# A change to a kernel

A Trainium2 kernel in raw Bass. Each change is traced through the code before it is run; then its result is given, and at the end why.

## The inputs

From the reference program:

~~~python
D_MODEL = 1024
BATCH = 1
SEQ = 2048
DEPTH = 1
DEC_BATCH = 1
DEC_SEQ = 32
PAST_LEN = 1024
CHUNK = 64
MIX_WIDTH = D_MODEL
SB_WIDTH = MIX_WIDTH // 2
SB_HEAD_DIM = 64
SB_HEADS = SB_WIDTH // SB_HEAD_DIM
POOL_WIDTH = MIX_WIDTH - SB_WIDTH
POOL_WINDOWS = (2, 4, 8, 16)
POOL_GROUPS = len(POOL_WINDOWS)
POOL_GC = POOL_WIDTH // POOL_GROUPS
POOL_HIST = max(POOL_WINDOWS) - 1
IN_WIDTH = 3 * SB_WIDTH + POOL_WIDTH
D_FF = -(-8 * D_MODEL // (3 * 256)) * 256
Q_BLOCK = 128
ALPHA = (2 * DEPTH) ** 0.25
BETA = (8 * DEPTH) ** -0.25
LN_EPS = 1e-5
kernel_name = "stickbreak_pool_hybrid_stream_step"
_drawn_inputs = setup_inputs
def setup_inputs(seed: int = 0) -> dict:
    key = jax.random.key(seed)
    ks = jax.random.split(key, 16)
    f32 = jnp.float32
    nrm = lambda k_, s: jax.random.normal(k_, s, f32)
    col_scale = jnp.concatenate([jnp.ones((2 * SB_WIDTH,), f32), jnp.full((SB_WIDTH,), BETA, f32),
                                 jnp.ones((POOL_WIDTH,), f32)])
    return {
        "x_prompt": nrm(ks[0], (BATCH, SEQ, D_MODEL)),
        "x_sample": nrm(ks[1], (DEC_BATCH, DEC_SEQ, D_MODEL)),
        "cache_k": nrm(ks[2], (DEC_BATCH, PAST_LEN, SB_HEADS, SB_HEAD_DIM)),
        "cache_v": nrm(ks[3], (DEC_BATCH, PAST_LEN, SB_HEADS, SB_HEAD_DIM)) * BETA,
        "state_pool": nrm(ks[4], (DEC_BATCH, POOL_HIST, POOL_WIDTH)),
        "w_in": nrm(ks[5], (D_MODEL, IN_WIDTH)) * (D_MODEL ** -0.5) * col_scale[None, :],
        "pool_w": nrm(ks[6], (POOL_GROUPS, POOL_GC, POOL_GC)) * (POOL_GC ** -0.5),
        "pool_scale": 1.0 + 0.02 * nrm(ks[7], (POOL_WIDTH,)),
        "w_out": nrm(ks[8], (MIX_WIDTH, D_MODEL)) * (MIX_WIDTH ** -0.5) * BETA,
        "ln1_g": 1.0 + 0.02 * nrm(ks[9], (D_MODEL,)),
        "ln1_b": 0.02 * nrm(ks[10], (D_MODEL,)),
        "w_gate": nrm(ks[11], (D_MODEL, D_FF)) * (D_MODEL ** -0.5),
        "w_up": nrm(ks[12], (D_MODEL, D_FF)) * (D_MODEL ** -0.5) * BETA,
        "w_down": nrm(ks[13], (D_FF, D_MODEL)) * (D_FF ** -0.5) * BETA,
        "ln2_g": 1.0 + 0.02 * nrm(ks[14], (D_MODEL,)),
        "ln2_b": 0.02 * nrm(ks[15], (D_MODEL,)),
    }
def setup_inputs(seed=0):
    import zlib
    import numpy as np
    out = dict(_drawn_inputs(seed))
    spreads = {}
    factors = {'cache_k': 20.968,
     'pool_scale': 22.05,
     'ln1_g': 2.813,
     'ln1_b': 2.873,
     'ln2_g': 8.238,
     'ln2_b': 8.231,
     'cache_v': 4.312}
    for name, (base, spread) in spreads.items():
        noise = np.random.default_rng([zlib.crc32(name.encode()), seed]).standard_normal(out[name].shape)
        drawn = base * np.exp(spread * noise) if base else spread * noise
        out[name] = __import__('jax').numpy.asarray(drawn.astype(out[name].dtype))
    for name, factor in factors.items():
        out[name] = (out[name] * factor).astype(out[name].dtype)
    return out
~~~

## The kernel

This version passes the check below. Parts that the changes do not touch are left out, as marked.

~~~python
from collections import namedtuple
from contextlib import ExitStack, contextmanager
import concourse.bass as bass
from concourse import mybir
F32 = mybir.dt.float32
F32R = mybir.dt.float32r
ALU = mybir.AluOpType
ACT = mybir.ActivationFunctionType
P = 128
D = 1024
KD = D // P
SEQ = 2048
DEC = 32
TOK = SEQ + DEC
# ... lines 15 to 18 left out
HEADS = 8
# ... lines 20 to 29 left out
TB = 416
NB = TOK // TB
BLOCKS = 4
BT = 4
BW = BT * P
# ... lines 35 to 51 left out
ITEMS = list_items()
N = len(ITEMS)
BASE = [next(n for n in range(N) if ITEMS[n].block == b) for b in range(BLOCKS)] + [N]
def r32(ap):
    return ap.bitcast(F32)
def build(nc, x_prompt, x_sample, cache_k, cache_v, state_pool, w_in, pool_w, pool_scale, w_out,
          ln1_g, ln1_b, w_gate, w_up, w_down, ln2_g, ln2_b,
          y_prompt, y_sample, k_prompt, v_prompt, pool_prompt, k_sample, v_sample, pool_sample):
    xp = x_prompt.rearrange("a t d -> (a t) d")
    xs = x_sample.rearrange("a t d -> (a t) d")
    ck = cache_k.rearrange("a t h d -> (a t) (h d)")
    cv = cache_v.rearrange("a t h d -> (a t) (h d)")
    sp = state_pool.rearrange("a t c -> (a t) c")
# ... lines 65 to 73 left out
    kT_d = nc.dram_tensor("kT_scratch", [2, SBW, TOK], F32R).ap()
    kcT_d = nc.dram_tensor("kcT_scratch", [2, SBW, PAST], F32R).ap()
    mixT_d = nc.dram_tensor("mixT_scratch", [2, D, TOK], F32R).ap()
    vp_d = nc.dram_tensor("v_scratch", [HEADS, PT, P, 2 * HD], F32R).ap()
    vs_d = nc.dram_tensor("v_sample_scratch", [HEADS, DEC, 2 * HD], F32R).ap()
    vc_d = nc.dram_tensor("v_cache_scratch", [HEADS, CT, P, 2 * HD], F32R).ap()
    top = ExitStack()
    used = []
    def sem(n):
        used.append(nc.alloc_semaphore(name=n))
        return used[-1]
# ... lines 85 to 96 left out
    def sb(ctx, n, shape, dt=F32):
        return ctx.enter_context(nc.sbuf_tensor(n, shape, dt))
    with top:
        passed = nc.alloc_semaphore(name="passed")
        bank = [top.enter_context(nc.psum_tensor(f"bank{i}", [P, 512], F32)) for i in range(8)]
# ... lines 102 to 117 left out
    filled, made, cast = sem("c_filled"), sem("c_made"), sem("c_cast")
# ... lines 119 to 139 left out
def transpose_inputs(nc, sem, sb, passed, bank, ident, xp, xs, ck, cv, xT, kcT_d, vc_d):
    NX, NK = 4, 2
# ... lines 142 to 145 left out
        x_loaded = [sem(f"x_loaded{u}") for u in range(NX)]
        vin = [sb(mem, f"vin{u}", [P, SBW]) for u in range(NK)]
        vparts = [sb(mem, f"vparts{u}", [P, HEADS, 2, HD], F32R) for u in range(NK)]
        k_loaded = [sem(f"kc_loaded{u}") for u in range(NK)]
# ... lines 150 to 165 left out
                def load_x(t, u, times, rows):
                    sp.wait_ge(turned, t - NX + 1 + PRIME)
                    sp.sem_inc(passed, 1)
                    if rows == P:
                        sp.dma_start(xin[u][:], xp[bass.ds(t * P, P), :]).then_inc(x_loaded[u], 16)
                    else:
                        sp.dma_start(xin[u][0:DEC, :], xs).then_inc(x_loaded[u], 16)
# ... lines 173 to 184 left out
                def turn_x(t, u, times, rows):
                    pe.wait_ge(x_loaded[u], 16 * times + 16)
                    pe.wait_ge(lo_done, t - 1 + PRIME)
                    for k in range(KD):
                        m = pe.transpose(bank[2 * (u % 2) + k // 4][:, (k % 4) * P:(k % 4) * P + rows],
                                         xin[u][0:rows, k * P:(k + 1) * P], ident[0:rows, 0:rows])
                    m.then_inc(turned, 1)
# ... lines 192 to 260 left out
def project(nc, ctx, sem, sb, passed, bank, ident, xT, w_in, sp_in, pool_w, pool_scale,
# ... lines 262 to 276 left out
    pw = [sb(ctx, f"pw_{n}", [P, 4, P], F32R) for n in ("hi", "lo")]
# ... lines 278 to 292 left out
        sem(n) for n in ("d_done", "d_hi", "d_lo", "pooled_done", "pooled_out", "pooled_hi", "pooled_lo"))
# ... lines 294 to 303 left out
    U = 4 * NB
# ... lines 305 to 307 left out
        lo, hi = b * TB, (b + 1) * TB
# ... lines 309 to 311 left out
    with nc.Block() as block:
# ... lines 313 to 539 left out
        def _(dve):
# ... lines 541 to 595 left out
            for j in range(U + 1):
# ... lines 597 to 604 left out
                if j < U:
# ... lines 606 to 610 left out
                    src = here
                    for lv in range(c + 1):
# ... lines 613 to 615 left out
                        src = dst
# ... lines 617 to 626 left out
                if b == 1 and c > 0 or j == U:
                    done = c if j < U else 4
                    dve.wait_ge(hist_turned, done + 1)
                    if done > 1:
                        dve.wait_ge(stored, st_before("u", done - 1))
                    dve.tensor_copy(tails[:, 0, :], bank[6][:, 0:P]).then_inc(hist_done, 1)
                    dve.tensor_copy(tails[0:DEC, 1, :], bank[6][0:DEC, P:2 * P]).then_inc(hist_done, 1)
def stream(nc, ctx, sem, sb, passed, bank, ident, ident_r, mask_r, maskd_r, eps_t, qT_d, kT_d, kcT_d, vp_d, vs_d, vc_d,
           mixT_d, xp, xs, w_out, ln1_g, ln1_b, w_gate, w_up, w_down, ln2_g, ln2_b, yp, ys):
# ... lines 636 to 642 stand in the diff
    ROOM = 67744
    x1T = [sb(ctx, f"x1T{j}", [P, KD, XW], F32R) for j in range(2)]
    acc = [sb(ctx, f"acc{u}", [P, BT, D]) for u in range(2)]
    acc_s = sb(ctx, "acc_s", [P, D])
    gain, bias = sb(ctx, "gain", [P, D]), sb(ctx, "bias", [P, D])
    stats, mv = sb(ctx, "stats", [P, BT + 1, 2, 6]), sb(ctx, "mv", [P, BT + 1, 2])
    lnv, rstd = sb(ctx, "lnv", [P, BT + 1]), sb(ctx, "rstd", [P, BT + 1])
    zero_t, zero_r = sb(ctx, "zero_t", [P, 1]), sb(ctx, "zero_r", [P, P], F32R)
    def twice(n, dims):
        lo = sb(ctx, n, [P, *dims], F32R)
# ... lines 653 to 676 left out
    k_st = [piece(f"k_st{u}", (2, BW)) for u in range(RK)]
    v_st = [piece(f"v_st{u}", (BT, P)) for u in range(RK)]
    q_st = [piece(f"q_st{u}", (BW,)) for u in range(2)]
# ... lines 680 to 685 left out
    mixT = [piece(f"mixT{j}", (KD, XW)) for j in range(2)]
    wo = []
    for u in range(2):
        hi, lo = piece(f"wo_hi{u}", (KD, QW)), piece(f"wo_lo{u}", (KD, QW))
        wo.append([hi, lo, again(f"wo_raw{u}", (KD, QW), F32)])
    k_loaded, v_loaded = ([sem(f"{n}_loaded{u}") for u in range(RK)] for n in ("k", "v"))
    q_loaded = [sem(f"q_loaded{u}") for u in range(2)]
    q_zeroed, z_parts, av_parts = sem("q_zeroed"), sem("z_parts"), sem("av_parts")
    z_done, beta_done, rest_done, left_done, carry_done, a_done, turn_done, aT_hi, aT_lo, av_done = (
        sem(f"a_{n}") for n in ("z", "beta", "rest", "left", "carry", "a", "turn", "aT_hi", "aT_lo", "av"))
    o_moved, o_sum, o_hi_done, o_lo_done, o_stored = (
        sem(f"o_{n}") for n in ("moved", "sum", "hi", "lo", "stored"))
# ... lines 698 to 705 stand in the diff
    g_hi, g_lo, d_hi, d_lo = (sem(n) for n in ("g_hi", "g_lo", "d_hi", "d_lo"))
    gate_up, sig, silu, prod, h_hi, h_lo, down, summed = (
        sem(f"f_{n}") for n in ("gate_up", "sig", "silu", "prod", "h_hi", "h_lo", "down", "sum"))
    y_stored, filled = sem("y_stored"), sem("filled")
    GU_BANK, D_BANK, Z_BANK, T_BANK, O_BANK = 0, 2, 4, 6, 7
    z_ring = {b: [4, 5, 0, 1] if b == 0 else [4, 5] for b in range(BLOCKS)}
    t_ring = {b: [6, 2, 3] if b == 0 else [6] for b in range(BLOCKS)}
    z_at, z_prev, t_at, t_prev = [], [], [], []
    z_user, t_user = {}, {}
    for n, it in enumerate(ITEMS):
# ... lines 716 to 733 left out
    for n, it in enumerate(ITEMS):
        if n == it.macro:
# ... lines 736 to 738 left out
            if it.first:
                last = max(m for m in range(N) if ITEMS[m].group == it.group)
# ... lines 741 to 749 left out
        it = ITEMS[u]
# ... lines 751 to 754 left out
        it = ITEMS[u]
# ... lines 756 to 760 left out
    A_STEPS = [BASE[b + 1] - BASE[b] + DRAIN for b in range(BLOCKS)]
    def tiles_of(b):
        return BT + (b == BLOCKS - 1)
    def tile(b, t):
        return acc_s[:, :] if t == BT else acc[b % 2][:, t, :]
    def rows_of(t):
# ... lines 767 to 779 stand in the diff
    def ln_index(which, b):
        return LN.index((which, b))
    SLOTS = 264
    due = {}
    def spread(ticks, first, end):
        for i, tick in enumerate(ticks):
            due.setdefault(first + i * (end - first) // len(ticks), []).append(tick)
    def attention_ticks(b):
# ... lines 788 to 802 stand in the diff
        return bank[(GU_BANK if n == 0 else Z_BANK) + g]
    d_before = [2 * PAIRS * sum(tiles_of(a) for a in range(b)) for b in range(BLOCKS + 1)]
    def downs_done(b, p):
        return d_before[b] + 2 * tiles_of(b) * (p + 1)
    with nc.Block() as block:
        @block.sync
        def _(sp):
            def load_k(j):
                ld = k_loads[j]
                it, slot = ITEMS[macro_of_k[j]], k_st[ld.slot]
                if ld.parts_before is not None:
                    sp.wait_ge(z_parts, ld.parts_before)
                elif ld.freed_by is not None:
                    sp.wait_ge(z_done, ld.freed_by + 1)
                rows = slice(ld.head * HD, ld.head * HD + HD)
                for half in range(2):
                    s = slice(half * HD, half * HD + HD)
                    if not it.sample:
                        src = kT_d[:, rows, it.chunk * BW:(it.chunk + 1) * BW]
                    elif it.chunk < 2:
                        src = kcT_d[:, rows, it.chunk * BW:(it.chunk + 1) * BW]
                    else:
                        src = kT_d[:, rows, SEQ:TOK]
# ... lines 826 to 828 left out
            def load_v(j):
                ld = v_loads[j]
# ... lines 831 to 841 left out
            def load_q(j):
# ... lines 843 to 848 left out
                for half in range(2):
# ... lines 850 to 854 left out
                    else:
                        for h in range(4):
                            at0 = h * P + h * DEC
                            row = (ld.head + h) * HD
                            sp.dma_start(r32(slot[s, at0:at0 + DEC]), r32(qT_d[half, row:row + HD, SEQ:TOK]))\
                              .then_inc(q_loaded[ld.slot], 16)
            def store_o(g):
                it = ITEMS[group_last[g]]
                sp.wait_ge(o_lo_done, g + 1)
                for j, part in enumerate((o_hi, o_lo)):
                    if it.sample:
                        dst = mixT_d[j, it.head * HD:(it.head + 4) * HD, SEQ:TOK].rearrange("(h d) t -> d h t", h=4)
                        src = part[:, 0:4 * DEC].rearrange("d (h t) -> d h t", h=4)
                    else:
                        dst = mixT_d[j, it.head * HD:(it.head + 1) * HD, it.block * BW:(it.block + 1) * BW]
                        src = part[:, :]
                    sp.dma_start(r32(dst), r32(src)).then_inc(o_stored, 16)
# ... lines 872 to 875 left out
            loads_at = {}
            for loads, macros, lag, f in ((q_loads, macro_of_q, 1, load_q), (k_loads, macro_of_k, 1, load_k),
                                          (v_loads, macro_of_v, AT_V + 1, load_v)):
                for j, ld in enumerate(loads):
# ... lines 880 to 889 stand in the diff
            def load_parameters(which, b):
                i = ln_index(which, b)
                if i:
# ... lines 893 to 898 stand in the diff
                sp.dma_start(wo[c % 2][2][:], w_out.rearrange("(k p) n -> p k n", p=P)[:, :, c * QW:(c + 1) * QW])\
                  .then_inc(wo_loaded[c % 2], 16)
            def mixing(b, m):
                nt = tiles_of(b)
# ... lines 903 to 927 stand in the diff
            def load_gate(L):
                P0, e, g = L // 4, L // 2 % 2, L % 2
# ... lines 930 to 942 left out
            def store_y(b, t):
                sp.wait_ge(shifted, ln_tiles[ln_index(2, b)] + t + 1)
                dst = ys if t == BT else yp[b * BW + t * P:b * BW + (t + 1) * P, :]
                sp.dma_start(dst, tile(b, t)[rows_of(t), :]).then_inc(y_stored, 16)
# ... lines 947 to 954 left out
            for b in range(BLOCKS):
                for p in range(PAIRS):
                    pair = PAIRS * b + p
                    more = pair + 1 < PAIRS * BLOCKS
# ... lines 959 to 966 left out
                    if p:
                        for d in range(2 * tiles_of(b)):
                            background(next(slot))
                    for i in range(4):
                        if i == 0:
                            load_down(b, p)
                        background(next(slot))
                    for i in range(4):
                        if i == 0 and more:
                            load_gate(4 * pair + 5)
                        background(next(slot))
# ... lines 978 to 984 stand in the diff
                    for d in range(2 * BT):
                        background(next(slot))
            load_parameters(2, BLOCKS - 1)
            for t in range(BT + 1):
                store_y(BLOCKS - 1, t)
            sp.wait_ge(y_stored, 16 * (BT * BLOCKS + 1))
# ... lines 991 to 1022 stand in the diff
                if t_prev[u] is not None:
                    pe.wait_ge(aT_lo, t_prev[u] + 1)
                if it.sample:
# ... lines 1026 to 1034 left out
            def values(u):
# ... lines 1036 to 1041 left out
                if u == it.macro and not it.sample:
                    pe.wait_ge(v_loaded[held[0].slot], held[0].done)
                if it.sample:
                    if opens_group(u):
                        pe.matmul(out[:, 0:P], ident_r[:], zero_r[:], start=True, stop=True)
                    for h, ld in enumerate(held):
                        pe.wait_ge(v_loaded[ld.slot], ld.done)
# ... lines 1049 to 1056 left out
                else:
                    for j in range(2):
                        m = pe.matmul(out[:, cols], v_st[held[0].slot][:, u - it.macro, :], aT[u % 2][j][:, cols],
                                      start=opens_group(u) and j == 0, stop=closes_group(u) and j == 1)
# ... lines 1061 to 1068 stand in the diff
                    values(lo + s - AT_V)
            def mixing(b, m):
                j, nt = m - MIX_SUM, tiles_of(b)
                if not 0 <= j < 4 * nt:
# ... lines 1073 to 1079 stand in the diff
                    pe.wait_ge(m_added, mix_count(b) + j - 1)
                for k in range(KD):
                    for i, (a, w) in enumerate(((0, 0), (0, 1), (1, 0))):
                        x = pe.matmul(bank[Z_BANK + j % 2][:, 0:QW], mixT[a][:, k, cols_of(t)], wo[c % 2][w][:, k, :],
                                      start=k == 0 and i == 0, stop=k == KD - 1 and i == 2)
                x.then_inc(m_sums, 1)
            def background(slot):
                for kind, b, s in due.get(slot, ()):
                    (attention, mixing)[kind](b, s)
            def turn_x(b, t):
                done = BT * b + t
                pe.wait_ge(shifted, ln_tiles[ln_index(1, b)] + t + 1)
                pe.wait_ge(prod, 2 * PAIRS * b)
                pe.wait_ge(x_lo, done)
                for k in range(KD):
                    m = pe.transpose(bank[GU_BANK + k // 4][:, (k % 4) * P:(k % 4 + 1) * P],
                                     tile(b, t)[:, k * P:(k + 1) * P], ident[:, :])
                m.then_inc(x_turned, 1)
            def gate(b, p, e, g, i):
                pair = PAIRS * b + p
                L = 4 * pair + 2 * e + g
# ... lines 1101 to 1132 left out
            pe.wait_ge(filled, 3)
# ... lines 1134 to 1140 left out
            for b in range(BLOCKS):
                for p in range(PAIRS):
# ... lines 1143 to 1145 left out
                    if p:
                        for d in range(2 * tiles_of(b)):
                            downs(b, p - 1, d)
                            background(next(slot))
                    for e, g in ((0, 1), (1, 0), (1, 1)):
                        for i in range(4):
# ... lines 1152 to 1164 stand in the diff
                lo, hi = BASE[b], BASE[b + 1]
                n = lo + s - AT_BETA
                if lo <= n < hi:
                    it = ITEMS[n]
                    z = bank[z_at[n]][:, 0:it.width]
                    act.wait_ge(z_done, n + 1)
                    if n >= RB:
                        old = ITEMS[n - RB]
                        act.wait_ge(turn_done, old.macro + old.size)
                    act.activation(beta[n % RB][:, 0:it.width], z, ACT.Sigmoid).then_inc(beta_done, 1)
                    act.activation(z, z, ACT.Sigmoid, scale=-1.0).then_inc(rest_done, 1)
                u = lo + s - AT_HI
                if lo <= u < hi:
# ... lines 1178 to 1181 left out
                    act.activation(aT[u % 2][0][:, cols], bank[t_at[u]][:, cols], ACT.Copy).then_inc(aT_hi, 1)
                u = lo + s - AT_V - 2
                if lo <= u < hi and closes_group(u):
                    g, w = ITEMS[u].group, P if ITEMS[u].sample else BW
                    act.wait_ge(o_sum, g + 1)
                    act.activation(o_hi[:, 0:w], o_t[:, 0:w], ACT.Copy).then_inc(o_hi_done, 1)
# ... lines 1188 to 1206 stand in the diff
            def gate_hi(L):
                act.wait_ge(g_loaded[L % 4], 16 * (L // 4 + 1))
                act.activation(gw[L % 4][0][:], gw[L % 4][2][:], ACT.Copy).then_inc(g_hi, 1)
            def down_hi(pair, e):
                act.wait_ge(d_loaded[e], 16 * (pair + 1))
                act.activation(dw[e][0][:], dw[e][2][:], ACT.Copy).then_inc(d_hi, 1)
# ... lines 1213 to 1227 left out
            def turned_hi(b, t):
                done = BT * b + t
                act.wait_ge(x_turned, done + 1)
                cols = cols_of(t) if t < BT else slice(BW, XW)
                for q in range(2):
                    src = bank[GU_BANK + q][:, :].rearrange("p (k n) -> p k n", k=4)
# ... lines 1234 to 1244 left out
            for b in range(BLOCKS):
                for p in range(PAIRS):
                    pair = PAIRS * b + p
                    more = pair + 1 < PAIRS * BLOCKS
                    for i in range(4):
                        background(next(slot))
                        if i == 1 and p:
                            hidden_hi(b, p - 1, 1)
                        if i == 2 and pair:
                            gate_hi(4 * pair + 2)
# ... lines 1255 to 1275 stand in the diff
                        if i == 3:
                            down_hi(pair, 0)
                    for i in range(4):
# ... lines 1279 to 1283 left out
                        if i == 3 and more:
                            gate_hi(4 * pair + 5)
                if b < BLOCKS - 1:
                    for d in range(2 * BT):
# ... lines 1288 to 1302 stand in the diff
                lo, hi = BASE[b], BASE[b + 1]
                u = lo + s - AT_V - 1
                if lo <= u < hi and closes_group(u):
# ... lines 1306 to 1314 left out
                if lo <= n < hi:
# ... lines 1316 to 1320 left out
                    dve.tensor_tensor_scan(out[:, 0:w][:, ::-1], bank[z_at[n]][:, 0:w][:, ::-1],
                                           zero_t[:, 0:1].broadcast_to([P, w]), out[:, w:w + 1],
                                           ALU.mult, ALU.max).then_inc(left_done, 1)
                u = lo + s - AT_HI
                if lo <= u < hi:
                    cols = columns(u)
                    dve.wait_ge(aT_hi, u + 1)
                    dve.tensor_tensor(aT[u % 2][1][:, cols], bank[t_at[u]][:, cols], r32(aT[u % 2][0][:, cols]),
                                      ALU.subtract).then_inc(aT_lo, 1)
# ... lines 1330 to 1335 left out
            def statistics(i, t):
                b, x = LN[i][1], ln_tiles[i] + t
                for half in range(2):
                    m = dve.bn_stats(stats[:, t, half, :], tile(b, t)[:, half * 512:half * 512 + 512])
                m.then_inc(bn, 1)
# ... lines 1341 to 1354 stand in the diff
                j = m - MIX_ADD
                if 0 <= j < 4 * nt:
                    c, t = divmod(j, nt)
                    if j == 0:
                        dve.wait_ge(x_loaded, 16 * (BT * (b + 1) + (nt > BT)))
                    dve.wait_ge(m_sums, mix_count(b) + j + 1)
                    x = tile(b, t)[:, c * QW:(c + 1) * QW]
                    dve.scalar_tensor_tensor(x, x, ALPHA, bank[Z_BANK + j % 2][:, 0:QW], ALU.mult, ALU.add)\
                       .then_inc(m_added, 1)
                i = ln_index(1, b)
                t = m - stats_step(b)
# ... lines 1366 to 1374 stand in the diff
            def gate_lo(L):
                dve.wait_ge(g_hi, L + 1)
                dve.tensor_tensor(gw[L % 4][1][:], gw[L % 4][2][:], r32(gw[L % 4][0][:]), ALU.subtract)\
                   .then_inc(g_lo, 1)
            def down_lo(pair, e):
                dve.wait_ge(d_hi, 2 * pair + e + 1)
                dve.tensor_tensor(dw[e][1][:], dw[e][2][:], r32(dw[e][0][:]), ALU.subtract).then_inc(d_lo, 1)
# ... lines 1382 to 1413 left out
            def turned_lo(b, t):
                done = BT * b + t
                dve.wait_ge(x_hi, done + 1)
                cols = cols_of(t) if t < BT else slice(BW, XW)
                for q in range(2):
                    src = bank[GU_BANK + q][:, :].rearrange("p (k n) -> p k n", k=4)
                    to = (slice(None), slice(4 * q, 4 * q + 4), cols)
                    m = dve.tensor_tensor(x1T[1][to], src[:, :, rows_of(t)], r32(x1T[0][to]), ALU.subtract)
                m.then_inc(x_lo, 1)
# ... lines 1423 to 1435 left out
            for b in range(BLOCKS):
                for p in range(PAIRS):
                    pair = PAIRS * b + p
                    more = pair + 1 < PAIRS * BLOCKS
                    for i in range(4):
# ... lines 1441 to 1446 left out
                            hidden_lo(b, p - 1, 1)
                        if i == 3 and pair:
                            gate_lo(4 * pair + 2)
# ... lines 1450 to 1481 stand in the diff
                            down_lo(pair, 0)
                        if i == 1:
                            times_gate(b, p, 1)
                        if i == 2:
                            down_lo(pair, 1)
                if b < BLOCKS - 1:
                    for d in range(2 * BT):
                        background(next(slot))
# ... lines 1490 to 1499 stand in the diff
                    hidden_lo(b, PAIRS - 1, 1)
            b = BLOCKS - 1
            last = ln_index(2, b)
            for t in range(BT + 1):
                for half in range(2):
# ... lines 1505 to 1511 stand in the diff
                lo, hi = BASE[b], BASE[b + 1]
                n = lo + s
                if n < hi:
# ... lines 1515 to 1517 left out
                    if it.first:
                        if n == lo and lo:
                            pool.wait_ge(m_sums, mix_count(b))
                        pool.memset(out[:, it.width:it.width + 1], 1.0).then_inc(carry_done, 1)
                    else:
                        pool.wait_ge(left_done, prev_chunk(n) + 1)
# ... lines 1524 to 1526 left out
                if lo <= n < hi:
                    w, x = ITEMS[n].width, beta[n % RB]
                    pool.wait_ge(left_done, n + 1)
                    pool.wait_ge(carry_done, n + 1)
                    pool.tensor_tensor(x[:, 0:w], x[:, 0:w], left[n % RL][:, 1:w + 1], ALU.mult).then_inc(a_done, 1)
            def affine(i, t):
                x, done = tile(LN[i][1], t), ln_tiles[i] + t
# ... lines 1534 to 1541 stand in the diff
                if 0 <= t < tiles_of(b):
                    affine(ln_index(1, b), t)
            def zero_queries(g):
                ld = q_loads[q_of[g]]
                if ld.freed_by is not None:
                    pool.wait_ge(z_done, ld.freed_by + 1)
                pool.memset(r32(q_st[ld.slot][:]), 0.0).then_inc(q_zeroed, 1)
# ... lines 1549 to 1551 left out
            def background(slot):
                for kind, b, s in due.get(slot, ()):
                    if kind == 0 and (b, s) in zero_at:
                        zero_queries(zero_at[b, s])
                    (attention, mixing)[kind](b, s)
# ... lines 1557 to 1561 left out
            for b in range(BLOCKS):
                for p in range(PAIRS):
                    for i in range(4):
                        background(next(slot))
                    if p:
                        for d in range(2 * tiles_of(b)):
# ... lines 1568 to 1578 stand in the diff
                if b < BLOCKS - 1:
                    for d in range(2 * BT):
                        background(next(slot))
            last = ln_index(2, BLOCKS - 1)
# ... lines 1583 to 1604 left out
~~~

## The check

Each version is built for the chip and then run in the instruction-level simulator with its race detector on. The run must end, and the outputs must be finite and agree with the reference within bounds. A version can fail by a data race, a semaphore race, a deadlock, NaN or inf, wrong values, a read of memory that it has not written, or a refusal by the build. The simulator fills memory that was never written with NaN and refuses most reads of bytes that still belong to an earlier tile. The race detector takes semaphore waits and drains, with what follows from them, as order. Queue order serves between TensorE's matmuls and transposes, except in the row-tile case below; on another engine it does not order a compute instruction's write after an earlier compute instruction's read, whatever the distance. It also counts as data races, when nothing orders them, two engines on one PSUM bank and 32-partition quadrant, reads included; two matmuls from different row tiles of one tiling mode into one bank and quadrant; and two Pool instructions in which different Q7 cores both read or both write the same 16 partitions, the cores being counted from each operand's start partition. A wait on an engine's compute instruction covers its earlier compute instructions. Most reads of SBUF or PSUM bytes last written under another tensor's name are refused, padding included.

## Change 1, to the kernel above

~~~diff
--- before.py
+++ after.py
@@ -636,7 +636,7 @@
     XW = BW + DEC
     SAMPLE_ROWS, SAMPLE_COLS = slice(P - DEC, P), slice(XW - P, XW)
     RB, RL, RK = 11, 5, 3
-    AT_BETA, AT_LEFT, AT_A, AT_TURN, AT_HI, AT_V = 1, 2, 3, 7, 8, 9
+    AT_BETA, AT_LEFT, AT_A, AT_TURN, AT_HI, AT_V = 1, 1, 2, 6, 7, 8
     DRAIN = AT_V + 4
     QW = 256
     PAIRS = FC // 2
@@ -698,8 +698,8 @@
     mixT_loaded, x_loaded, par_loaded = sem("mixT_loaded"), sem("x_loaded"), sem("par_loaded")
     wo_loaded = [sem(f"wo_loaded{u}") for u in range(2)]
     wo_hi, wo_lo, m_sums, m_added = (sem(n) for n in ("wo_hi", "wo_lo", "m_sums", "m_added"))
-    bn, var, lnd, rs, normed, scaled, shifted = (
-        sem(f"n_{n}") for n in ("bn", "var", "ln", "rs", "normed", "scaled", "shifted"))
+    bn, var, lnd, rs, centred, normed, shifted = (
+        sem(f"n_{n}") for n in ("bn", "var", "ln", "rs", "centred", "normed", "shifted"))
     x_turned, x_hi, x_lo = (sem(f"x_{n}") for n in ("turned", "hi", "lo"))
     g_loaded = [sem(f"g_loaded{u}") for u in range(4)]
     d_loaded = [sem(f"d_loaded{u}") for u in range(2)]
@@ -767,13 +767,14 @@
         return SAMPLE_ROWS if t == BT else slice(0, P)
     def cols_of(t):
         return SAMPLE_COLS if t == BT else slice(t * P, t * P + P)
-    MIX_SUM, MIX_ADD = 3, 4
+    LEAD, PIECES = 10, 10
+    MIX_SUM, MIX_ADD = LEAD + 2, LEAD + 3
     def mix_count(b):
         return 4 * sum(tiles_of(a) for a in range(b))
     def stats_step(b):
         return MIX_ADD + 3 * tiles_of(b) + 1
     def norm_step(b):
-        return stats_step(b) + tiles_of(b) + 2
+        return stats_step(b) + tiles_of(b) + 1
     M_STEPS = [norm_step(b) + tiles_of(b) + 1 for b in range(BLOCKS)]
     LN = [(1, 0), (1, 1), (2, 0), (1, 2), (2, 1), (1, 3), (2, 2), (2, 3)]
     ln_tiles = [sum(tiles_of(b) for _, b in LN[:i]) for i in range(len(LN) + 1)]
@@ -788,15 +789,10 @@
         return [(0, b, s) for s in range(A_STEPS[b])]
     def mix_ticks(b):
         return [(1, b, s) for s in range(M_STEPS[b])]
-    spread(attention_ticks(1), 0, 120)
-    spread(mix_ticks(1)[:1], 121, 122)
-    spread(mix_ticks(1)[1:], 138, 200)
-    spread(attention_ticks(2), 201, SLOTS + 140)
-    spread(mix_ticks(2)[:1], SLOTS + 141, SLOTS + 142)
-    spread(mix_ticks(2)[1:], SLOTS + 158, SLOTS + 220)
-    spread(attention_ticks(3), SLOTS + 221, 2 * SLOTS + 170)
-    spread(mix_ticks(3)[:1], 2 * SLOTS + 171, 2 * SLOTS + 172)
-    spread(mix_ticks(3)[1:], 2 * SLOTS + 188, 2 * SLOTS + 254)
+    for b, first, mix, end in ((1, 0, 104, 196), (2, 196, SLOTS + 128, SLOTS + 220),
+                               (3, SLOTS + 220, 2 * SLOTS + 160, 2 * SLOTS + 252)):
+        spread(attention_ticks(b), first, mix)
+        spread(mix_ticks(b), mix, end)
     def chunks(b):
         return [(0, BW)] if b < BLOCKS - 1 else [(0, XW // 2), (XW // 2, XW // 2)]
     def gu_bank(g, n):
@@ -880,10 +876,11 @@
                     b = ITEMS[macros[j]].block
                     loads_at.setdefault((b, step_of(ld, lag, b)), []).append((f, j))
             def attention(b, s):
-                if s == 0 and b > 0:
-                    sp.wait_ge(m_sums, mix_count(b))
-                for f, j in loads_at.get((b, s), ()):
-                    f(j)
+                if s == A_STEPS[b] // 2:
+                    load_x(b)
+                if s > 0 or b == 0:
+                    for f, j in loads_at.get((b, s), ()):
+                        f(j)
                 u = BASE[b] + s - AT_V - 3
                 if BASE[b] <= u < BASE[b + 1] and closes_group(u):
                     store_o(ITEMS[u].group)
@@ -893,6 +890,24 @@
                     sp.wait_ge(shifted, ln_tiles[i])
                 for dst, src in zip((gain, bias), (ln1_g, ln1_b) if which == 1 else (ln2_g, ln2_b)):
                     sp.dma_start(dst[:], src.rearrange("(a n) -> a n", a=1).broadcast_to([P, D])).then_inc(par_loaded, 16)
+            def load_piece(b, x):
+                if x in (0, 5):
+                    load_wo(b, x // 5)
+                else:
+                    j, q = divmod(x - 1 - (x > 5), 4)
+                    k = slice(2 * q, 2 * q + 2)
+                    src = mixT_d[j].rearrange("(k p) t -> p k t", p=P)
+                    sp.dma_start(r32(mixT[j][:, k, 0:BW]), r32(src[:, k, b * BW:(b + 1) * BW])).then_inc(mixT_loaded, 16)
+                    if tiles_of(b) > BT and q == 3:
+                        sp.dma_start(r32(mixT[j][:, :, BW:XW]), r32(src[:, :, SEQ:TOK])).then_inc(mixT_loaded, 16)
+            def load_x(b):
+                if b >= 2:
+                    sp.wait_ge(y_stored, 16 * BT * (b - 1))
+                for t in range(BT):
+                    sp.dma_start(tile(b, t), xp[b * BW + t * P:b * BW + (t + 1) * P, :]).then_inc(x_loaded, 16)
+                if tiles_of(b) > BT:
+                    sp.wait_ge(filled, 3)
+                    sp.dma_start(acc_s[SAMPLE_ROWS, :], xs).then_inc(x_loaded, 16)
             def load_wo(b, c):
                 if c >= 2:
                     sp.wait_ge(m_sums, mix_count(b) + (c - 1) * tiles_of(b))
@@ -903,25 +918,17 @@
                 if m == 0:
                     groups = max(it.group for it in ITEMS if it.block == b) + 1
                     sp.wait_ge(o_stored, 16 * o_issues[groups])
-                    load_wo(b, 0)
-                    for j in range(2):
-                        sp.dma_start(r32(mixT[j][:, :, 0:BW]), r32(mixT_d[j].rearrange("(k p) t -> p k t", p=P)
-                                                                   [:, :, b * BW:(b + 1) * BW])).then_inc(mixT_loaded, 16)
-                        if nt > BT:
-                            sp.dma_start(r32(mixT[j][:, :, BW:XW]), r32(mixT_d[j].rearrange("(k p) t -> p k t", p=P)
-                                                                        [:, :, SEQ:TOK])).then_inc(mixT_loaded, 16)
-                    if b >= 2:
-                        sp.wait_ge(y_stored, 16 * BT * (b - 1))
-                    for t in range(BT):
-                        sp.dma_start(tile(b, t), xp[b * BW + t * P:b * BW + (t + 1) * P, :]).then_inc(x_loaded, 16)
-                    if nt > BT:
-                        sp.wait_ge(filled, 3)
-                        sp.dma_start(acc_s[SAMPLE_ROWS, :], xs).then_inc(x_loaded, 16)
-                    load_wo(b, 1)
                     load_parameters(1, b)
+                if m < LEAD:
+                    for x in range(m * PIECES // LEAD, (m + 1) * PIECES // LEAD):
+                        load_piece(b, x)
                 for c in (2, 3):
                     if m == MIX_SUM + (c - 1) * nt:
                         load_wo(b, c)
+                if m == MIX_SUM + 4 * nt and b < BLOCKS - 1:
+                    sp.wait_ge(m_sums, mix_count(b + 1))
+                    for f, j in loads_at.get((b + 1, 0), ()):
+                        f(j)
             def background(slot):
                 for kind, b, s in due.get(slot, ()):
                     (attention, mixing)[kind](b, s)
@@ -978,7 +985,7 @@
                     for i in range(4):
                         if i == 0 and more:
                             load_gate(4 * pair + 6)
-                        if p == 0 and b:
+                        if p == 1 and b:
                             store_y(b - 1, i)
                         background(next(slot))
                 if b < BLOCKS - 1:
@@ -991,32 +998,31 @@
             sp.wait_ge(o_stored, 16 * o_issues[-1])
         @block.tensor
         def _(pe):
-            def scores(n):
+            def scores(n, heads):
                 it = ITEMS[n]
                 z = bank[z_at[n]][:, 0:it.width]
                 queries = q_loads[q_of[it.group]]
-                if n == it.macro and it.first:
-                    pe.wait_ge(q_loaded[queries.slot], queries.done)
-                if z_prev[n] is not None:
-                    pe.wait_ge(left_done, z_prev[n] + 1)
-                if n - BASE[it.block] < 4 and it.block:
-                    pe.wait_ge(m_added, mix_count(it.block))
-                q = q_st[queries.slot]
                 keys = [k_loads[j] for j in k_of[it.macro]]
-                for h, ld in enumerate(keys):
+                if 0 in heads:
+                    if n == it.macro and it.first:
+                        pe.wait_ge(q_loaded[queries.slot], queries.done)
+                    if z_prev[n] is not None:
+                        pe.wait_ge(left_done, z_prev[n] + 1)
+                    if n - BASE[it.block] < 4 and it.block:
+                        pe.wait_ge(m_added, mix_count(it.block))
+                for h in heads:
+                    slot = keys[h].slot
                     if n == it.macro:
-                        pe.wait_ge(k_loaded[ld.slot], ld.done)
+                        pe.wait_ge(k_loaded[slot], keys[h].done)
                     who = h if it.sample else it.tile
                     for j in range(2):
                         last = h == len(keys) - 1 and j == 1
                         if it.first and last:
                             pe.matmul(z[:, it.width - P:it.width], ident_r[:], (maskd_r if it.sample else mask_r)[:],
                                       start=False, stop=False, skip_group_check=True)
-                        m = pe.matmul(z, q[:, who * P:(who + 1) * P], k_st[ld.slot][:, j, 0:it.width],
+                        m = pe.matmul(z, q_st[queries.slot][:, who * P:(who + 1) * P], k_st[slot][:, j, 0:it.width],
                                       start=h == 0 and j == 0, stop=last)
-                    if it.sample and h < 3:
-                        m.then_inc(z_parts, 1)
-                m.then_inc(z_done, 1)
+                    m.then_inc(z_parts if h < len(keys) - 1 else z_done, 1)
             def turn(u):
                 it = ITEMS[u]
                 pe.wait_ge(a_done, it.macro + it.size)
@@ -1061,8 +1067,11 @@
                 m.then_inc(av_done, 1)
             def attention(b, s):
                 lo, hi = BASE[b], BASE[b + 1]
-                if lo + s < hi:
-                    scores(lo + s)
+                n = lo + s
+                if n < hi:
+                    scores(n, range(2, 4) if ITEMS[n].sample else range(1))
+                if n + 1 < hi and ITEMS[n + 1].sample:
+                    scores(n + 1, range(2))
                 if lo <= lo + s - AT_TURN < hi:
                     turn(lo + s - AT_TURN)
                 if lo <= lo + s - AT_V < hi:
@@ -1073,7 +1082,7 @@
                     return
                 c, t = divmod(j, nt)
                 if j == 0:
-                    pe.wait_ge(mixT_loaded, 32 * (b + 1) + 32 * (nt > BT))
+                    pe.wait_ge(mixT_loaded, 128 * (b + 1) + 32 * (nt > BT))
                 if t == 0:
                     pe.wait_ge(wo_lo, 4 * b + c + 1)
                 if mix_count(b) + j >= 2:
@@ -1152,13 +1161,13 @@
                             gate(b, p, e, g, i)
                             background(next(slot))
                 for d in range(2 * tiles_of(b)):
+                    if b < BLOCKS - 1:
+                        background(next(slot))
+                        if d % 2 == 0:
+                            turn_x(b + 1, d // 2)
                     downs(b, PAIRS - 1, d)
-                    if b < BLOCKS - 1:
-                        background(next(slot))
-                        if d % 2:
-                            turn_x(b + 1, d // 2)
-                        if d == 2 * BT - 1 and tiles_of(b + 1) > BT:
-                            turn_x(b + 1, BT)
+                    if d == 2 * BT - 2 and b < BLOCKS - 1 and tiles_of(b + 1) > BT:
+                        turn_x(b + 1, BT)
         @block.scalar
         def _(act):
             def attention(b, s):
@@ -1188,19 +1197,28 @@
             def deviation(i, tiles, op):
                 act.wait_ge(var, ln_tiles[i] + tiles.stop)
                 act.preload_act_table_set("natural_log_exp_and_others")
-                act.wait_ge(normed, ln_tiles[i])
+                act.wait_ge(normed, ln_tiles[i] + (tiles.start if i == len(LN) - 1 else 0))
                 act.activation(lnv[:, tiles], mv[:, tiles, 1:2].rearrange("p t a -> p (t a)"), ACT.Ln, bias=eps_t[:])\
                    .then_inc(lnd, 1)
                 act.wait_ge(lnd, op + 1)
                 act.activation(rstd[:, tiles], lnv[:, tiles], ACT.Exp, scale=-0.5).then_inc(rs, 1)
+            def norm(i, t, op):
+                x = tile(LN[i][1], t)
+                act.wait_ge(rs, op + 1)
+                act.wait_ge(centred, ln_tiles[i] + t + 1)
+                act.activation(x, x, ACT.Copy, scale=rstd[:, t:t + 1]).then_inc(normed, 1)
             def mixing(b, m):
                 nt = tiles_of(b)
                 for c in range(4):
-                    if m == (1, 2, MIX_SUM + 2 * nt - 1, MIX_SUM + 3 * nt - 1)[c]:
+                    if m == (LEAD, LEAD + 1, MIX_SUM + 2 * nt - 1, MIX_SUM + 3 * nt - 1)[c]:
                         act.wait_ge(wo_loaded[c % 2], 16 * (2 * b + c // 2 + 1))
                         act.activation(wo[c % 2][0][:], wo[c % 2][2][:], ACT.Copy).then_inc(wo_hi, 1)
+                i = ln_index(1, b)
                 if m == norm_step(b) - 1:
-                    deviation(ln_index(1, b), slice(0, nt), ln_index(1, b))
+                    deviation(i, slice(0, nt), i)
+                t = m - norm_step(b)
+                if 0 <= t < nt:
+                    norm(i, t, i)
             def background(slot):
                 for kind, b, s in due.get(slot, ()):
                     (attention, mixing)[kind](b, s)
@@ -1255,21 +1273,19 @@
                     if p:
                         for d in range(2 * tiles_of(b)):
                             background(next(slot))
-                            if d == 2:
-                                gate_hi(4 * pair + 3)
-                            if d == 5 and more:
-                                gate_hi(4 * pair + 4)
                     for i in range(4):
                         background(next(slot))
                         if i == 0:
                             sigmoid(b, p, 0)
                         if i == 1 and p == 0 and b:
                             deviation(ln_index(2, b - 1), slice(0, BT), ln_index(2, b - 1))
-                        if i == 2 and p == 0 and pair:
+                        if p == 1 and b:
+                            norm(ln_index(2, b - 1), i, ln_index(2, b - 1))
+                        if i == 2 and pair:
                             gate_hi(4 * pair + 3)
                     for i in range(4):
                         background(next(slot))
-                        if i == 0 and p == 0:
+                        if i == 0 and more:
                             gate_hi(4 * pair + 4)
                         if i == 1:
                             hidden_hi(b, p, 0)
@@ -1288,15 +1304,16 @@
                         background(next(slot))
                         if d == 0:
                             hidden_hi(b, PAIRS - 1, 1)
-                        if d % 2:
+                        if d % 2 == 0:
                             turned_hi(b + 1, d // 2)
-                        if d == 2 * BT - 1 and tiles_of(b + 1) > BT:
+                        if d == 2 * BT - 2 and tiles_of(b + 1) > BT:
                             turned_hi(b + 1, BT)
                 else:
                     hidden_hi(b, PAIRS - 1, 1)
             last = ln_index(2, BLOCKS - 1)
             for t in range(BT + 1):
                 deviation(last, slice(t, t + 1), last + t)
+                norm(last, t, last + t)
         @block.vector
         def _(dve):
             def attention(b, s):
@@ -1341,14 +1358,16 @@
                 dve.wait_ge(bn, x + 1)
                 dve.sem_inc(passed, 1)
                 dve.bn_aggr(mv[:, t, :], stats[:, t, :, :].rearrange("p a b -> p (a b)")).then_inc(var, 1)
-            def norm(i, t, op):
+            def centre(i, t):
                 x = tile(LN[i][1], t)
-                dve.wait_ge(rs, op + 1)
-                dve.tensor_scalar(x, x, mv[:, t, 0:1], rstd[:, t:t + 1], ALU.subtract, ALU.mult).then_inc(normed, 1)
+                if t == 0:
+                    dve.wait_ge(par_loaded, 32 * (i + 1))
+                dve.wait_ge(var, ln_tiles[i] + t + 1)
+                dve.scalar_tensor_tensor(x, x, mv[:, t, 0:1], gain[:], ALU.subtract, ALU.mult).then_inc(centred, 1)
             def mixing(b, m):
                 nt = tiles_of(b)
                 for c in range(4):
-                    if m == (1, 2, MIX_SUM + 2 * nt - 1, MIX_SUM + 3 * nt - 1)[c]:
+                    if m == (LEAD, LEAD + 1, MIX_SUM + 2 * nt - 1, MIX_SUM + 3 * nt - 1)[c]:
                         dve.wait_ge(wo_hi, 4 * b + c + 1)
                         dve.tensor_tensor(wo[c % 2][1][:], wo[c % 2][2][:], r32(wo[c % 2][0][:]), ALU.subtract)\
                            .then_inc(wo_lo, 1)
@@ -1366,9 +1385,9 @@
                 if 0 <= t < nt:
                     dve.wait_ge(m_added, mix_count(b) + 3 * nt + t + 1)
                     statistics(i, t)
-                t = m - norm_step(b)
+                t = m - stats_step(b) - 1
                 if 0 <= t < nt:
-                    norm(i, t, i)
+                    centre(i, t)
             def background(slot):
                 for kind, b, s in due.get(slot, ()):
                     (attention, mixing)[kind](b, s)
@@ -1450,32 +1469,26 @@
                         if p == 0 and b:
                             dve.wait_ge(summed, d_before[b] - 2 * BT + 2 * i + 2)
                             statistics(ln_index(2, b - 1), i)
+                        if p == 1 and b:
+                            centre(ln_index(2, b - 1), i)
                     if p:
                         for d in range(2 * tiles_of(b)):
                             background(next(slot))
                             add_down(b, p - 1, d)
-                            if d == 3:
-                                gate_lo(4 * pair + 3)
-                            if d == 6 and more:
-                                gate_lo(4 * pair + 4)
                     for i in range(4):
                         background(next(slot))
                         if i == 1:
                             times_gate(b, p, 0)
-                        if i == 3 and p == 0 and pair:
+                        if i == 3 and pair:
                             gate_lo(4 * pair + 3)
-                        if i >= 2 and p == 0 and b:
-                            norm(ln_index(2, b - 1), i - 2, ln_index(2, b - 1))
                     for i in range(4):
                         background(next(slot))
                         if i == 0:
                             times_up(b, p, 0)
-                        if i == 1 and p == 0:
+                        if i == 1 and more:
                             gate_lo(4 * pair + 4)
                         if i == 2:
                             hidden_lo(b, p, 0)
-                        if i >= 2 and p == 0 and b:
-                            norm(ln_index(2, b - 1), i, ln_index(2, b - 1))
                     for i in range(4):
                         background(next(slot))
                         if i == 0:
@@ -1490,10 +1503,10 @@
                         if d == 0:
                             times_up(b, PAIRS - 1, 1)
                             hidden_lo(b, PAIRS - 1, 1)
+                        if d % 2 == 0:
+                            turned_lo(b + 1, d // 2)
                         add_down(b, PAIRS - 1, d)
-                        if d % 2:
-                            turned_lo(b + 1, d // 2)
-                        if d == 2 * BT - 1 and tiles_of(b + 1) > BT:
+                        if d == 2 * BT - 2 and tiles_of(b + 1) > BT:
                             turned_lo(b + 1, BT)
                 else:
                     times_up(b, PAIRS - 1, 1)
@@ -1505,7 +1518,7 @@
                     add_down(b, PAIRS - 1, 2 * t + half)
                 dve.wait_ge(summed, downs_done(b, PAIRS - 2) + 2 * t + 2)
                 statistics(last, t)
-                norm(last, t, last + t)
+                centre(last, t)
         @block.gpsimd
         def _(pool):
             def attention(b, s):
@@ -1534,8 +1547,6 @@
                 if t == 0:
                     pool.wait_ge(par_loaded, 32 * (i + 1))
                 pool.wait_ge(normed, done + 1)
-                pool.tensor_tensor(x, x, gain[:], ALU.mult).then_inc(scaled, 1)
-                pool.wait_ge(scaled, done + 1)
                 pool.tensor_tensor(x, x, bias[:], ALU.add).then_inc(shifted, 1)
             def mixing(b, m):
                 t = m - norm_step(b)
@@ -1568,11 +1579,9 @@
                             background(next(slot))
                     for i in range(4):
                         background(next(slot))
-                        if i >= 2 and p == 0 and b:
-                            affine(ln_index(2, b - 1), i - 2)
                     for i in range(4):
                         background(next(slot))
-                        if i >= 2 and p == 0 and b:
+                        if p == 1 and b:
                             affine(ln_index(2, b - 1), i)
                     for i in range(4):
                         background(next(slot))
~~~

### Trace

1. Hunks in order.
 - Lags: AT_LEFT 2 to 1, AT_A 3 to 2, AT_TURN 7 to 6, AT_HI 8 to 7, AT_V 9 to 8.
 - Semaphore `scaled` goes, `centred` comes.
 - LEAD = PIECES = 10; mix steps shift; `norm_step` is one earlier.
 - `due` table: new ranges for attention and mixing.
 - SP attention: `load_x(b)` at the middle step; step 0 loads move into the end of the previous mixing.
 - `load_piece` splits the mixT loads; `load_x` is split off.
 - `store_y(b - 1, i)` moves from p == 0 to p == 1.
 - PE `scores` takes heads; sample scores start a step early; mixT count becomes 128 per block; `turn_x` moves before `downs`.
 - ACT gets `norm`; `gate_hi` and `turned_hi` move.
 - DVE gets `centre`; `gate_lo` and `turned_lo` move.
 - Pool `affine` only adds the bias and moves to p == 1.

2. Lags. ACT at step s runs the two sigmoids of n = lo+s-1, and DVE runs the scan of the same n on z after them. Both lags are 1, on different queues joined by semaphores. Does the beta ring hold? ACT at n waits `turn_done` for the last item of the macro that holds n-11, whose turn comes 6 steps after its scores. The lag is shorter than before, so the wait is met sooner. Nothing circular appears in the printed waits.

3. mixT counts. Pieces 1 to 4 and 6 to 9 give j = 0, 1 and q = 0..3: x=1 gives (0,0), x=4 gives (0,3), x=6 gives divmod(4,4) = (1,0), x=9 gives (1,3). That is eight DMAs of 16 = 128 per block, plus 32 for block 3. PE waits `128 * (b + 1) + 32 * (nt > BT)`, the full sum, so no partial completion can satisfy it. The slices 2q:2q+2 cover 8 k-tiles.

4. Norm chain. Is the algebra kept? (x - mean)*gain, then *rstd, then +bias: the same up to rounding. `centre` waits `var`, which is incremented by `bn_aggr`, and at t == 0 `par_loaded`. `norm` waits `rs` and `centred`. `affine` waits `normed`. The last LN rewrites `rstd` one column at a time, with the wait at `tiles.start`. The scale is a [P,1] pointer, which the Trainium skill's ScalarE page allows. `scalar_tensor_tensor` reads only SBUF here, and all tiles start in quadrant 0.

5. Slot numbers, needed for the reordered SP work. D_FF = 2816, FC = 22, PAIRS = 11. A pair uses 16 `background(next(slot))` calls, plus 8 if p > 0 for blocks of 4 tiles. A block has 16 + 10*24 + 8 = 264 = SLOTS, which agrees with the constant. So block 1 starts at slot 264. In it p = 0 takes local 0..15. For p = 1: first section 16..19, downs 20..27, second section 28..31, third 32..35, fourth 36..39.

6. `due` for block 2: `(2, 196, SLOTS + 128, SLOTS + 220)`, so attention(2) runs over slots 196 to 392, `first + i * (end - first) // len(ticks)`. The middle tick is i = A_STEPS[2] // 2. For even A the slot is 196 + 98 = 294. For odd A = 2i+1 it is 196 + floor(98 - 98/A) = 293 (A < 98), or 293 for any larger A too. Local slots 30 or 29 of block 1, that is p = 1, second section.

7. What does SP do there? `if s == A_STEPS[b] // 2: load_x(b)`, and in it `if b >= 2: sp.wait_ge(y_stored, 16 * BT * (b - 1))`. For b = 2 the value is 64. `y_stored` is incremented only in `store_y`, 16 per tile. Sixty-four therefore needs the four tiles of block 0.

8. Where are those stores? In the SP loop's fourth section: `if p == 1 and b: store_y(b - 1, i)`. For block 0 this is b = 1, p = 1, local slots 36 to 39. Before the change they sat at p == 0, local 12 to 15. SP issues its stream in order, and a wait stops everything behind it, the stores included. At local 29/30 not one `store_y` has been issued, so `y_stored` is 0 and the wait wants 64.

9. Could another store lift the semaphore, for instance in left-out lines 947 to 954? The final wait is `sp.wait_ge(y_stored, 16 * (BT * BLOCKS + 1))` = 16*17. The printed stores number 3 blocks * 4 at `p == 1 and b` plus 5 at the end = 17. No other store fits that total. Could the slot counter on SP run otherwise? Lines 959 to 966 hide the first section, but its four slots are seen in the ACT, DVE and Pool loops. Both positions are counted on the same SP stream, and at 264 slots per block the table closes.

10. Was the old order safe? Formerly block 2's load stood in mixing step 0 at slot SLOTS+141, local 141, after stores at local 12 to 15. For block 3 now: attention(3) spans 484 to 688, middle about 586, local 58 of block 2, after local 39. So only block 2 is caught. For block 1 `load_x` has no wait, and acc[1] is unused until then.

11. What follows from the stop? SP never issues `load_gate(4 * pair + 5)` of the third section of that pair, so gate weights cease, likely PE stops on `g_lo`, and `turned` activity ends. The semaphore cannot grow from elsewhere, whatever the timing.

12. Remaining places. `gate_hi` order per pair is 4p+2, 4p+3, 4p+4, 4p+5, and `gate_lo` matches; each precedes the PE section that needs it. `turn_x(b+1, 0)` waits `prod`, which DVE raises with `times_up` at d == 0 before `turned_lo`, with no need of the new `downs`. `scores` for heads 0 and 1 a step early, followed by 2 and 3, keeps `z_parts` at three per sample chunk; its key-slot waits depend partly on left-out lines. These sample items belong to block 3, later than the stop.

13. Weighing. The stop in steps 6 to 9 holds on every schedule, because both the wait and the increments' source are on the SP queue with the wait first. No earlier race shows in the printed lines of blocks 0 and 1. The forecast is a hang: SP waits in `load_x(2)` for `y_stored` 64 while the four `store_y(0, i)` stand behind it.

Verdict before the run: it deadlocks (chance of passing: 4 in 100).

### Result

The version deadlocked.

~~~text
DeadlockException: Deadlock detected!
simulate(): machine quiescent with 14 timeline(s) still parked — deadlock:
  Core 0: SP waits for an instruction of its own.
  The program has branches, so an instruction said to be still to come may never run.
  Core 0: SP is stuck at I-4453 (DMACopy, kernel.py:907): y_stored (Sem207) is 0 and must be >= 64. SP I-4467 (DMACopy, kernel.py:953) would add 16, but comes 9 instructions after this wait, on the same engine; 16 more instructions would add to it.
  Core 0: DVE is stuck at I-25206 (EventSemaphore, just before kernel.py:1338): a_rest (Sem157) is 161 and must be >= 162. ACT I-21225 (Activation, kernel.py:1184) would add 1, but comes 3 instructions after I-21221, where ACT is stuck; 164 more instructions would add to it.
  Core 0: PL is stuck at I-29175 (EventSemaphore, just before kernel.py:1544): a_left (Sem158) is 161 and must be >= 162. DVE I-25207 (TensorScalarPtr, kernel.py:1338) would add 1, but comes 1 instruction after I-25206, where DVE is stuck; 164 more instructions wou
~~~

## Trying a fix

Steps 6 to 9 of the trace found this fault. SP is stuck at I-4453 with `y_stored` 0 against 64, and I-4467 stands 9 instructions later on SP. The repair must put `load_x(2)` behind all four `store_y(0, i)`, which cannot precede the p == 1 `affine` calls.

~~~diff
--- before.py
+++ after.py
@@ -877,5 +877,5 @@
                     loads_at.setdefault((b, step_of(ld, lag, b)), []).append((f, j))
             def attention(b, s):
-                if s == A_STEPS[b] // 2:
+                if s == 3 * A_STEPS[b] // 4:
                     load_x(b)
                 if s > 0 or b == 0:
~~~

At three quarters of attention, `load_x(2)` falls near slot 342, local 78 of block 1, behind the stores at local 36 to 39; `load_x(3)` falls near local 108 of block 2. Both still precede mixing, so x arrives before the DVE adds need it, and semaphore totals and memory stay as they were. The risk is a second fault in block 3, whose early sample scores and key loads rest partly on left-out lines and have not yet run. Chance of passing: 73 in 100.

The patched version passed the check.

The passing run confirms that SP now reaches the wait of `load_x(2)` after the four stores of block 0, and that no second fault shows in the simulator (the patched version was not run on a chip). This cures the fault with the wait value unchanged. It gives up part of the early load, in blocks 0 and 1 too, where `load_x` has no such wait. The margin rests on the ranges in `spread`. The try was wrong to place the early sample scores in block 3 and to say that they had not yet run: the counts in the message put the sample items before block 2, as the hindsight below shows.

## Why change 1 failed

A queue cannot pass its own wait for increments that it issues later. That follows from in-order issue on SP, as the code and the message show. The Trainium skill's hang page lists unsatisfiable semaphore waits as a kernel-level cause, so a chip would hang too (not run). Before the change the load of block 2 stood in mixing step 0, local 141, behind stores at local 12 to 15.

The trace in hindsight. The forecast of a hang was right. Steps 6 to 9 decided it, and the cause is the real one.

Step 6 is false in "293 (A < 98)"; its 293 for a larger odd A is right. An odd A below 98 gives at most 292, for example 292 at A = 51. Every such slot still precedes local 36, so the finding stands.

Step 11 is false in "`turned` activity ends": `turned` belongs to `transpose_inputs`, an earlier phase. Its "PE stops on `g_lo`" was a guess and is false too, though the printed part of the message names no PE wait: PE stops first in `turn`, on `aT_lo`, which the stopped DVE would raise.

Step 9's doubt about left-out stores is settled: one increment plus "16 more instructions" makes its 17. Its doubt about the left-out slots is settled by the order in the message, where the first increment comes 9 instructions after the wait. Step 12 credits `prod` to `times_up`, whose lines are left out, and the runs do not settle that. It also leaves the key-slot waits open; the patched version passed with them as they stand.

Step 12 is also false in "These sample items belong to block 3, later than the stop". ACT cannot pass `gate_hi(4 * pair + 5)` at local 39 of block 1, because SP would load those weights only at local 32, behind its stop. By local 39 ACT has run steps 0 to 59 of attention(2), which is 59 items at lag 1, and `a_rest` is 161, so 102 items came before block 2. The prompt items of blocks 0 and 1 are 8 * 4 * (1 + 2) = 96, so the other six are the sample items. The list of items is left out, so this rests on the message's counts: 161 + 1 + 164 = 326, which is 320 prompt items and 6 sample items.

To carry over. When a load with a wait, or the stores that feed its semaphore, move within one engine's issue stream, place both in slot numbers for each block and check that enough increments are issued before the wait.
